# A change to a kernel

A Trainium2 kernel in Tile. Each change is traced through the code before it is run; then its result is given, and at the end why.

## The inputs

From the reference program:

~~~python
D_MODEL = 2048
BATCH = 1
SEQ = 256
DEPTH = 2
HEAD_DIM = 128
REL_HEADS = 8
A_HEADS = REL_HEADS
A_KV_HEADS = 2
A_WINDOW = 128
B_HEADS = 8
C_HEADS = REL_HEADS
C_KV_GROUPS = 2
CMP_BLOCK = 32
CMP_STRIDE = 16
CMP_HIDDEN = 256
SEL_BLOCK = 64
N_SELECT = 8
C_WINDOW = 512
D_HEADS = 8
D_CONV = 4
GDN_CHUNK = 64
NUM_BUCKETS = 32
MAX_DISTANCE = 128
D_FF = 11 * D_MODEL // 4
FFN_CONV = 3
Q_BLOCK = 128
EPS = 1e-6
NEG_INF = -1e30
FORCE_SCORE = 1e9
SCALE = HEAD_DIM ** -0.5
EVEN_WIDTH = (A_HEADS + B_HEADS) * HEAD_DIM
ODD_WIDTH = (C_HEADS + D_HEADS) * HEAD_DIM
EVEN_SPLITS = (A_HEADS * HEAD_DIM, A_KV_HEADS * HEAD_DIM, A_KV_HEADS * HEAD_DIM,
               B_HEADS * HEAD_DIM, B_HEADS * HEAD_DIM, B_HEADS * HEAD_DIM, B_HEADS)
ODD_SPLITS = ((C_HEADS * HEAD_DIM,) + (C_KV_GROUPS * HEAD_DIM,) * 6 + (3 * C_HEADS,)
              + (D_HEADS * HEAD_DIM,) * 3 + (D_HEADS, D_HEADS, D_HEADS * HEAD_DIM))
EVEN_COLS = sum(EVEN_SPLITS)
ODD_COLS = sum(ODD_SPLITS)
~~~

The reference program's inputs, by name, type and shape:

~~~text
x: float32 [1, 256, 2048]
rel_bias: float32 [32, 8]
norm_mix: float32 [2, 2048]
norm_ffn: float32 [2, 2048]
norm_final: float32 [2048]
ev_w_in: float32 [1, 2048, 4616]
ev_b_forget: float32 [1, 8]
ev_sinks: float32 [1, 8]
ev_w_out: float32 [1, 2048, 2048]
od_w_in: float32 [1, 2048, 6696]
od_cmp_pos: float32 [1, 2, 32, 128]
od_cmp_w1: float32 [1, 2, 4096, 256]
od_cmp_w2: float32 [1, 2, 256, 128]
od_conv_w: float32 [1, 4, 3072]
od_a_log: float32 [1, 8]
od_dt_bias: float32 [1, 8]
od_gdn_norm: float32 [1, 128]
od_w_out: float32 [1, 2048, 2048]
ffn_w_up: float32 [2, 2048, 11264]
ffn_conv_w: float32 [2, 3, 5632]
ffn_conv_b: float32 [2, 5632]
ffn_w_down: float32 [2, 5632, 2048]
~~~

## The kernel

This version passes the check below. Parts that the changes do not touch are left out, as marked.

~~~python
from contextlib import ExitStack
import numpy as np
import concourse.bass as bass
import concourse.tile as tile
from concourse import mybir
from concourse._compat import with_exitstack
F32 = mybir.dt.float32
F32R = mybir.dt.float32r
I32 = mybir.dt.int32
AF = mybir.ActivationFunctionType
ALU = mybir.AluOpType
PSUM = bass.MemoryType.PSUM
DRAM = bass.MemoryType.DRAM
T = 256
DM = 2048
KT = 16
DFF = 5632
HT = DFF // 128
HH = HT // 2
SCALE = 128 ** -0.5
EPS = 1e-6
NEG = -1e30
DEPTH = 2
NW = 3
PF = (1,)
WI = 2
YR = 4
S1 = 2
S2 = 4
FO = 4
WF = 1
C1 = 2
C2 = 1
C3 = 3
C4 = 1
WC = 1
WN = 2
WQ = 3
FR = 4
FF = 2
W0 = 5
WP = 2
WE = 4
WT = 4
WS = 3
def _t5_bucket(dist):
    n = np.maximum(dist, 0)
    lr = np.log(np.maximum(n, 1).astype(np.float32) / np.float32(16)) / np.float32(np.log(128 / 16))
    large = np.minimum(16 + (lr * np.float32(16)).astype(np.int32), 31)
    return np.where(n < 16, n, large)
def _pack(parts):
    off, cols, o = {}, [], 0
    for name, a in parts:
        b = np.zeros((128, a.shape[1]), np.float32)
        b[:a.shape[0]] = a
        cols.append(b)
        off[name] = (o, a.shape[1])
        o += a.shape[1]
    return np.ascontiguousarray(np.concatenate(cols, 1)), off
def _consts():
# ... lines 61 to 76 left out
    pj = p % 64
    blk = (p[:, None] // 64) == (p[None, :] // 64)
    lv, lvt = [], []
    for s in (1, 2, 4, 8, 16, 32):
        a, b = pj[:, None], i64[None, :]
        same = (a // (2 * s)) == (b // (2 * s))
        lv.append((same & (a % (2 * s) < s) & (b % (2 * s) >= s)).astype(f))
        lvt.append((same & (a % (2 * s) >= s) & (b % (2 * s) < s)).astype(f))
    q = (np.arange(2)[:, None] * 128 + p[None, :])
    c = np.arange(16)
    cm = np.where((16 * c[None, None, :] + 31 <= q[:, :, None]) & (c < 15)[None, None, :], 0.0, NEG)
    c2, o2 = _pack([
# ... lines 89 to 92 left out
        ("cmask", np.concatenate([cm[0], cm[1]], 1).astype(f)),
        ("bones", blk.astype(f)),
        ("lt", np.concatenate([-lvt[0]] + lvt[1:], 1)),
    ])
    c3, o3 = _pack([
        ("btri", (blk & (p[:, None] <= p[None, :])).astype(f)),
        ("half", np.stack([p < 64, p >= 64], 1).astype(f)),
        ("swap", ((p[:, None] + 64) % 128 == p[None, :]).astype(f)),
# ... lines 101 to 104 left out
_VEC = {}
# ... lines 106 to 110 left out
def trunk(ctx, tc, a, out):
    nc = tc.nc
    V, A, G, P = nc.vector, nc.scalar, nc.gpsimd, nc.tensor
    ctx.enter_context(tc.manual_schedule())
    keep = ctx.enter_context(tc.tile_pool(name="keep", bufs=1))
    tmp = ctx.enter_context(tc.tile_pool(name="tmp", bufs=2))
    psm = ctx.enter_context(tc.tile_pool(name="psm", bufs=3, space=PSUM))
    pss = ctx.enter_context(tc.tile_pool(name="pss", bufs=1, space=PSUM))
    dram = ctx.enter_context(tc.tile_pool(name="dram", bufs=1, space=DRAM))
    def big(tag, shape, dt=F32, name=None):
        return keep.tile(shape, dt, tag=tag, name=name or tag)
    def bank(tag):
        return pss.tile([128, 512], F32, tag=tag, name=tag)
    loads, pieces, sides = [], [], []
    state = {"fr": FR, "nl": 0, "ns": 0, "i": 0}
    wf_tiles, sp_tiles = {}, {}
    def issue_load(l):
        src, n = loads[l]
        t = tmp.tile([128, 2048], F32, tag="wf", name="wf", bufs=3)
        nc.sync.dma_start(t[:, :n], src)
        wf_tiles[l] = t
    def split(i):
        pc = pieces[i]
        t = wf_tiles[pc["load"]]
        w = t[:, pc["off"]:pc["off"] + pc["n"]]
        if pc["native"]:
            sp_tiles[i] = (w, None)
            return
        wh = tmp.tile([128, 1024], F32R, tag="wh", name="wh", bufs=NW)
        wl = tmp.tile([128, 1024], F32R, tag="wl", name="wl", bufs=NW)
        n = pc["n"]
        fr = pc["fr"]
        m = n // fr
        def part(c, e):
            A.copy(wh[:, c], w[:, c])
            e.tensor_tensor(wl[:, c], w[:, c], wh[:, c].bitcast(F32), op=ALU.subtract)
        for q in range(fr):
            frags.append(lambda c=slice(q * m, q * m + m if q < fr - 1 else n),
                         e=G if i > 12 and fr == 4 and q in PF else V: part(c, e))
        sp_tiles[i] = (wh, wl)
    frags = []
    def settle():
        while frags:
            frags.pop(0)()
    def step_sides():
        for s in list(sides):
            s[1] -= 1
            if s[1] > 0 or (s[2] is not None and not s[2]()):
                continue
            advance(s)
    def advance(s):
        try:
            r = next(s[0])
        except StopIteration:
            sides.remove(s)
            s[3] = True
            return
        s[2] = r if callable(r) else None
        s[1] = 0 if callable(r) else r
    def side(gen, now=False):
        s = [gen, 0, None, False]
        if now:
            sides.insert(0, s)
            advance(s)
        else:
            sides.append(s)
        return s
    ready = {}
    def start(fn, ps, key):
        g = fn(ps)
        if g is not None:
            s = side(g, True)
            if key is not None:
                ready[key] = s
    def need(key):
        s = ready.pop(key, None)
        if s is not None:
            drain(s)
    def drain(s):
        while not s[3]:
            if s[2] is not None:
                assert s[2]()
            advance(s)
    pending = []
    norm = {"ready": True}
    def flush():
        if pending and norm["ready"]:
            pending.pop(0)()
    def room(n):
        while len(pending) > n:
            if norm["ready"]:
                flush()
            else:
                step_sides()
    def run():
        while state["i"] < len(pieces):
            i = state["i"]
            while state["ns"] < len(pieces) and state["ns"] < i + NW:
                l = pieces[state["ns"]]["load"]
                while state["nl"] < len(loads) and state["nl"] <= l + 2:
                    issue_load(state["nl"])
                    state["nl"] += 1
                split(state["ns"])
                state["ns"] += 1
            if i < 2:
                settle()
            pc = pieces[i]
            if pc["pre"]:
                pc["pre"]()
            wh, wl = sp_tiles.pop(i)
            pc["mm"](wh, wl)
            settle()
            if pc["after"]:
                pending.append(pc["after"])
                flush()
            state["i"] += 1
    def add_piece(load, off, n, mm, after=None, pre=None, native=False):
        pieces.append(dict(load=load, off=off, n=n, mm=mm, after=after, pre=pre, native=native, fr=state["fr"]))
    def hook():
        if frags:
            frags.pop(0)()
        step_sides()
        flush()
    def f_job(src, nk, rhs, evac, pre=None, key=None, tag=None, one=False):
        box = {}
        k0 = 0
        first = True
        while k0 < nk:
            lk = min(16, nk - k0)
            loads.append((src[:, k0:k0 + lk, :].rearrange("p k c -> p (k c)"), lk * 128))
            l = len(loads) - 1
            o = 0
            while o < lk:
                n = min(8, lk - o)
                kk = k0 + o
                def mm(wh, wl, kk=kk, n=n):
                    if kk == 0:
                        if not tag:
                            room(2)
                        box["ps"] = bank(tag) if tag else psm.tile([128, 512], F32, tag="mm", name="mm")
                    ps = box["ps"]
                    for q in range(n):
                        k = kk + q
                        xb = rhs(k)
                        c = slice(q * 128, (q + 1) * 128)
                        if one:
                            P.matmul(ps[:, 0:256], wh[:, c], xb[:, 0, :], start=k == 0, stop=False)
                            P.matmul(ps[:, 0:256], wh[:, c], xb[:, 1, :], start=False, stop=False)
                            P.matmul(ps[:, 0:256], wl[:, c], xb[:, 0, :], start=False, stop=k == nk - 1)
                        else:
                            P.matmul(ps, wh[:, c], xb.rearrange("p a t -> p (a t)"), start=k == 0, stop=False)
                            P.matmul(ps[:, 256:512], wl[:, c], xb[:, 0, :], start=False, stop=k == nk - 1)
                        if q % 2 or q == n - 1:
                            hook()
                last = k0 + o + n == nk
                add_piece(l, o * 128, n * 128, mm, (lambda: start(evac, box["ps"], key)) if last else None,
                          pre if first else None)
                first = False
                o += n
            k0 += lk
    def v_job(src, ncol, xs, evac, pre=None):
        box = {}
        per = 1024 // ncol
        k0 = 0
        while k0 < KT:
            lk = min(2 * per, KT - k0)
            loads.append((src[:, k0:k0 + lk, :].rearrange("p k c -> p (k c)"), lk * ncol))
            l = len(loads) - 1
            o = 0
            while o < lk:
                n = min(per, lk - o)
                kk = k0 + o
                def mm(wh, wl, kk=kk, n=n):
                    if kk == 0:
                        room(1)
                        box["ps"] = [psm.tile([128, 512], F32, tag="mm", name="mm") for _ in range(2)]
                    for q in range(n):
                        k = kk + q
                        c = slice(q * ncol, (q + 1) * ncol)
                        for b in range(2):
                            ps = box["ps"][b][:, :ncol]
                            xh = xs(k)[:, 0, b * 128:(b + 1) * 128]
                            xl = xs(k)[:, 1, b * 128:(b + 1) * 128]
                            P.matmul(ps, xh, wh[:, c], start=k == 0, stop=False)
                            P.matmul(ps, xl, wh[:, c], start=False, stop=False)
                            P.matmul(ps, xh, wl[:, c], start=False, stop=k == KT - 1)
                    hook()
                last = kk + n == KT
                add_piece(l, o * ncol, n * ncol, mm, (lambda: evac(box["ps"])) if last else None,
                          pre if kk == 0 else None)
                o += n
            k0 += lk
    def load_c(src, pack, tag, parts=128):
        t = big(tag, [128, pack.shape[1]], name=tag)
        nc.sync.dma_start(t, src)
        return t
    ident = c0 = big("c0", [128, 128])
    vec = big("vec", [128, _o])
    ones = big("ones", [128, 128])
    hT = big("hT", [128, KT, T])
    G.memset(ones, 1.0)
    nv = _VEC["g"][1]
    nc.scalar.dma_start(vec[:, :nv], a["vec"][:, :nv])
    A.activation(tmp.tile([128, 2], F32, tag="nv", name="warm")[:, :1], ones[:, :1], AF.Square)
    row = big("row", [128, 32])
    nc.scalar.dma_start(row, bass.AP(tensor=a["row"].tensor, offset=a["row"].offset, ap=[[0, 128], [1, 32]]))
    def vc(name, i, w=1):
        o = _VEC[name][0] + i
        return vec[:, o:o + w]
    def cs(t, pack, name, i=0, w=None, rows=128):
        o, n = pack[1][name]
        return t[:rows, o + i:o + i + (w or n)]
    xhl = big("xhl", [128, KT, 2, T], F32R)
    acc = {}
    def split_x(k, gi):
        g = vc("g", gi * 16 + k)
        A.activation(xhl[:, k, 0], hT[:, k], AF.Copy, scale=g)
        V.scalar_tensor_tensor(xhl[:, k, 1], hT[:, k], g, xhl[:, k, 0].bitcast(F32), op0=ALU.mult, op1=ALU.subtract)
    def squares(k):
        h = hT[:, k]
        if k == 0:
            acc["t"] = tmp.tile([128, T], F32, tag="acc", name="acc", bufs=1)
            A.activation(acc["t"], h, AF.Square)
        else:
            q = tmp.tile([128, T], F32, tag="sq", name="sq", bufs=1)
            A.activation(q, h, AF.Square)
            gadd(acc["t"], acc["t"], q)
        acc["n"] = k + 1
    def gmul(out, x, y):
        G.tensor_tensor(out, x, y, op=ALU.mult)
    def gadd(out, x, y):
        G.tensor_tensor(out, x, y, op=ALU.add)
    def rsqrt(y, v, n, it=3):
        t = tmp.tile([128, 16], F32, tag="rs", name="rs", bufs=2)[:, :n]
        V.tensor_scalar(t.bitcast(I32), v.bitcast(I32), 1, None, op0=ALU.logical_shift_right)
        V.tensor_scalar(y.bitcast(I32), t.bitcast(I32), -1.0, float(0x5f3759df), op0=ALU.mult, op1=ALU.add)
        for _ in range(it):
            yield
            V.scalar_tensor_tensor(t, y, -0.5, y, op0=ALU.mult, op1=ALU.mult)
            V.tensor_tensor(t, t, v, op=ALU.mult)
            V.scalar_tensor_tensor(y, t, 1.5, y, op0=ALU.add, op1=ALU.mult)
    def rsqrt_now(*x):
        for _ in rsqrt(*x):
            pass
    R = {}
    def norm_gen(scaled=False, w=4):
        yield lambda: acc.get("n") == KT
        yield w
        acc["n"] = 0
        ps = bank("s4")
        for b in range(2):
            P.matmul(ps[:, b:b + 1], acc["t"][:, b * 128:(b + 1) * 128], ones[:, 0:1], start=True, stop=True)
        v = tmp.tile([128, 2], F32, tag="nv", name="nv")
        col = tmp.tile([128, 2], F32, tag="rcol", name="rcol")
        V.tensor_scalar(v, ps[:, 0:2], 1.0 / DM, EPS, op0=ALU.mult, op1=ALU.add)
        rsqrt_now(col, v, 2)
        yield 2 * w
        ps = bank("s4")
        for b in range(2):
            P.transpose(ps[:, b * 128:(b + 1) * 128], col[:, b:b + 1].to_broadcast([128, 128]), ident)
        bc = tmp.tile([128, T], F32, tag="rbc", name="rbc", bufs=1)
        A.copy(bc, ps[:, :T])
        R["col"], R["bc"] = col, bc
        if scaled:
            bs = tmp.tile([128, T], F32, tag="rbs", name="rbs", bufs=1)
            A.activation(bs, ps[:, :T], AF.Copy, scale=SCALE)
            R["bs"] = bs
        norm["ready"] = True
    def fsum(ps):
        tb = tmp.tile([128, T], F32, tag="tb", name="tb", bufs=2)
        A.copy(tb, ps[:, T:2 * T])
        yield WF
        t = tmp.tile([128, T], F32, tag="ta", name="ta", bufs=2)
        V.tensor_tensor(t, ps[:, :T], tb, op=ALU.add)
        return t
    def to_res(k, gi, scaled):
        def ev(ps):
            t = yield from fsum(ps)
            e = V if k > 12 else G
            if scaled:
                e.tensor_tensor(t, t, R["bc"], op=ALU.mult)
            e.tensor_tensor(hT[:, k], hT[:, k], t, op=ALU.add)
            if gi == "none":
                return
            y = YR if k < 12 else 2
            yield 4 if scaled else y
            if gi is not None:
                split_x(k, gi)
                yield y
            squares(k)
        return ev
    fin = {}
    def to_out(k):
        g = vc("g", 64 + k)
        def ev(ps):
            if k == 0:
                fin["o"] = big("t16_1", [128, KT, T], name="o")
            o = fin["o"][:, k]
            if k == KT - 1:
                fin["ps"] = fps = bank("s4")
                for b in range(2):
                    P.matmul(fps[:, b:b + 1], acc["t"][:, b * 128:(b + 1) * 128], ones[:, 0:1], start=b == 0, stop=False)
                t = tmp.tile([128, T], F32, tag="ta", name="ta", bufs=2)
                V.tensor_tensor(t, ps[:, :T], R["bc"], op=ALU.mult)
                V.tensor_tensor(t, t, hT[:, k], op=ALU.add)
                q = tmp.tile([128, T], F32, tag="sq", name="sq", bufs=1)
                V.tensor_tensor(q, t, t, op=ALU.mult)
# ... lines 418 to 420 left out
            t = yield from fsum(ps)
            gmul(t, t, R["bc"])
            gadd(hT[:, k], hT[:, k], t)
            yield 3
            squares(k)
            A.activation(o, hT[:, k], AF.Copy, scale=g)
        return ev
    def xk(k):
        need(("x", k))
        return xhl[:, k]
    def hsplit(dst_h, dst_l, ps, eng=None):
        A.copy(dst_h, ps)
        (eng or V).tensor_tensor(dst_l, ps, dst_h.bitcast(F32), op=ALU.subtract)
    def softplus(x, n, name):
        t = [tmp.tile([128, n], F32, tag=f"sp{q}", name=f"sp{q}", bufs=1) for q in range(5)]
        na, e, s, s2, p = t
        V.tensor_scalar(na, x, -1.0, None, op0=ALU.mult)
        V.tensor_tensor(na, na, x, op=ALU.min)
        A.activation(e, na, AF.Exp)
        V.tensor_scalar(s2, e, 2.0, None, op0=ALU.add)
# ... lines 441 to 445 left out
            V.scalar_tensor_tensor(p, p, 1.0 / m, s2, op0=ALU.add, op1=ALU.mult)
        V.scalar_tensor_tensor(p, p, 1.0, s, op0=ALU.add, op1=ALU.mult)
        V.tensor_scalar(e, x, 0.0, None, op0=ALU.max)
        res = tmp.tile([128, n], F32, tag=name, name=name, bufs=1)
        V.scalar_tensor_tensor(res, p, 2.0, e, op0=ALU.mult, op1=ALU.add)
        return res
    cb = big("t16_1", [128, _CB[0].shape[1]], name="cb")
    nc.scalar.dma_start(cb[:32], a["cb"][:32])
    rb = tmp.tile([32, 8], F32, tag="rb", name="rb", bufs=1)
    nc.scalar.dma_start(rb, a["rel_bias"])
    scr = [dram.tile([8, 384], F32, name=f"scr{q}") for q in range(2)]
    def bias_gen():
        yield 6
        ps = bank("s0")
        P.matmul(ps[:8, :384], rb, cs(cb, _CB, "onehot", rows=32), start=True, stop=True)
        brow = []
        for q, m in enumerate(("mask_a", "mask_c")):
            brow.append(tmp.tile([8, 384], F32, tag=f"E{q}", name="brow", bufs=1))
            V.tensor_tensor(brow[q], ps[:8, :384], cs(cb, _CB, m, rows=8), op=ALU.add)
        for q in range(2):
            yield 4
            nc.scalar.dma_start(scr[q], brow[q])
        yield 16
        state["bias"] = True
    def load_bias(q, h, tag):
        t = tmp.tile([128, T], F32, tag=tag, name="bias", bufs=1)
        r = scr[q]
        nc.scalar.dma_start(t, bass.AP(tensor=r.tensor, offset=r.offset + h * 384 + 1, ap=[[1, 128], [1, T]]))
        return t
    def last_keys(t, n):
        return bass.AP(tensor=t.tensor, offset=t.offset + n - 1, ap=[t.ap[0], [-1, n]])
    def small(tag, n, bufs=1):
        return tmp.tile([128, n], F32, tag=tag, name=tag, bufs=bufs)
    def head_gen(h, tags, u, q, k, v, add1, add0, oT, extra=None, sink=None):
        S = bank(tags[0])
        last = extra is None
        P.matmul(S[:, 0:T], q[:, 128:256], k, start=True, stop=last)
        if extra:
            el, er = extra
            P.matmul(S[:, 0:T], el[:, 128:256], er, start=False, stop=True)
        P.matmul(S[:, T:384], q[:, 0:128], k[:, 0:128], start=True, stop=last)
        if extra:
            P.matmul(S[:, T:384], el[:, 0:128], er[:, 0:128], start=False, stop=True)
        yield 2
        E = tmp.tile([128, 512], F32, tag=f"E{u}", name="E", bufs=1)
        mx, nm, sm = (small(f"{n}{u}", 2, 1) for n in ("mx", "nm", "sm"))
        V.tensor_tensor_reduce(E[:, 0:T], S[:, 0:T], add1, 1.0, -3e38, ALU.add, ALU.max, mx[:, 0:1])
        V.tensor_tensor_reduce(E[:, T:384], S[:, T:384], add0, 1.0, -3e38, ALU.add, ALU.max, mx[:, 1:2])
        if sink is not None:
            V.tensor_scalar(nm, mx, sink, -1.0, op0=ALU.max, op1=ALU.mult)
        else:
# ... lines 497 to 499 left out
        A.activation(E[:, T:384], E[:, T:384], AF.Exp, bias=nm[:, 1:2], accum_out=sm[:, 1:2])
        if sink is not None:
            es = small(f"es{u}", 2, 1)
            A.activation(es, nm, AF.Exp, bias=sink)
        yield 2
        if sink is not None:
            V.tensor_add(sm, sm, es)
        V.reciprocal(sm, sm)
# ... lines 508 to 514 left out
        PT = tmp.tile([128, 512], F32, tag=f"PT{u}", name="PT", bufs=1)
        A.copy(PT[:, :384], pt[:, :384])
        yield 4
        po = bank(tags[0])
# ... lines 519 to 522 left out
    def even_mixer():
# ... lines 524 to 541 left out
        lsd = tmp.tile([128, 2, 40], F32, tag="lsd", name="lsd", bufs=1)
        G.memset(lsd, 0.0)
        crow = tmp.tile([40, T], F32, tag="cT0", name="crow", bufs=1)
        def c_gen():
# ... lines 546 to 557 left out
            done["c"] = True
        def ev_q(h):
            def ev(ps):
                t = yield from fsum(ps)
                gmul(qa[:, h], t, R["bs"])
                done["qa"] += 1
            return ev
        def ev_k(g):
            def ev(ps):
                t = yield from fsum(ps)
                gmul(ka[:, g], t, R["bc"])
            return ev
        def ev_vaf(ps):
            for b in range(2):
                A.activation(va[:, b], ps[b][:, :256], AF.Copy, scale=R["col"][:, b:b + 1])
                V.scalar_tensor_tensor(fx[:, b * 8:b * 8 + 8], ps[b][:, 256:264], R["col"][:, b:b + 1], bf,
                                       op0=ALU.mult, op1=ALU.add)
            done["va"] = 1
            side(c_gen())
        def ev_vb(n):
            def ev(ps):
                for b in range(2):
                    A.activation(vb[:, b, n * 512:(n + 1) * 512], ps[b], AF.Copy, scale=R["col"][:, b:b + 1])
                done["vb"] += 1
            return ev
        qk = {}
        def ev_qkb(h, j):
            def ev(ps):
                t = yield from fsum(ps)
                if j == 0:
                    qk[h] = tmp.tile([128, 2, T], F32, tag=f"n{h % 4}", name="qkb", bufs=1)
                gmul(qk[h][:, j], t, R["bs"] if j == 0 else R["bc"])
                done["qb"] += j
            return ev
        def a_gen():
            for h in range(8):
                yield lambda: done["qa"] > h and done["va"] and state.get("bias")
                if h == 0:
                    nxt = load_bias(0, 0, "bias0")
# ... lines 597 to 604 left out
        def ep(h):
            G.tensor_copy(el[h % 2][0:8], ident[0:8, h:h + 1].to_broadcast([8, T]))
            V.tensor_scalar(el[h % 2][32:40], crow[32:40], ident[32:40, 32 + h:33 + h], None, op0=ALU.mult)
        def b_gen():
            nonlocal oB
            for h in range(8):
                yield lambda: done["qb"] > h and done["c"]
                if h == 0:
                    oB = big("t16_1", [128, 8, 2, T], F32R, name="oB")
                    ep(0)
                if h < 7:
                    ep(h + 1)
                yield WQ
                e = el[h % 2]
                yield from head_gen(h, ("s2", "s3"), 1, qk[h][:, 0], qk[h][:, 1],
                                    lambda b: vb[:, b, h * 128:(h + 1) * 128],
                                    causal, causal[:, 128:], oB[:, h], extra=(e, er))
        x = xk
        wF, wV0, wV1 = a["w_evF"], a["w_evV0"], a["w_evV1"]
        blk = iter(range(26))
        for g in range(2):
            f_job(wF[next(blk)], 16, x, ev_k(g))
        for h in range(8):
            f_job(wF[next(blk)], 16, x, ev_q(h), tag={1: "s2", 2: "s3"}.get(h))
            if h == 2:
                v_job(wV0, 264, x, ev_vaf)
        ag = side(a_gen())
        for n in range(2):
            v_job(wV1[n], 512, x, ev_vb(n))
        for h in range(8):
            for j in range(2):
                f_job(wF[next(blk)], 16, x, ev_qkb(h, j))
        bg = side(b_gen())
        wo = a["w_evO"]
        for n in range(16):
            f_job(wo[n, :, 0:8], 8, lambda k: oA[:, k], to_res(n, "none", False),
                  pre=(lambda: drain(ag)) if n == 0 else None)
        state["fr"] = FO
        for n in range(16):
            f_job(wo[n, :, 8:16], 8, lambda k: oB[:, k], to_res(n, 2, False), key=("x", n),
                  pre=(lambda: drain(bg)) if n == 0 else None)
    def ffn(l, gi_next):
        wu, wd = a[f"w_up{l}"], a[f"w_dn{l}"]
        state["fr"] = FF
        def hid(half):
            ts = [big("t8_0", [128, 4, 2, T], F32R, name="hid0"), big("t8_1", [128, 4, 2, T], F32R, name="hid1"),
                  big("t8_2", [128, 4, 2, T], F32R, name="hid2"), big("t16_0", [128, 8, 2, T], F32R, name="hid3"),
                  big("t4", [128, 2, 2, T], F32R, name="hid4")]
            return [t[:, q] for t in ts for q in range(t.shape[1])]
        for half in range(2):
            box = {}
            for jj in range(HH):
                j = half * HH + jj
                def ev_u(ps, jj=jj, half=half, box=box):
                    if jj == 0:
                        box["h"] = hid(half)
                    tb = tmp.tile([128, T], F32, tag="tb", name="tb", bufs=2)
                    A.copy(tb, ps[:, T:2 * T])
                    u = tmp.tile([128, T], F32, tag=f"n{jj % 2}", name="u", bufs=1)
                    V.tensor_tensor(u, ps[:, :T], tb, op=ALU.add)
                    box["u"] = u
                def ev_g(ps, jj=jj, j=j, box=box, half=half):
                    u = box["u"]
                    t = yield from fsum(ps)
                    gp = tmp.tile([128, T + 4], F32, tag=f"E{j % 2}", name="gp", bufs=1)
                    G.memset(gp[:, 0:2], 0.0)
                    gmul(gp[:, 2:T + 2], t, R["bc"])
                    yield 4
                    cw = lambda i: vc("fcw", (l * 3 + i) * HT + j)
                    c = tmp.tile([128, T], F32, tag=f"PT{j % 2}", name="cv", bufs=1)
                    A.activation(c, gp[:, 2:T + 2], AF.Identity, scale=cw(2), bias=vc("fcb", l * HT + j))
                    V.scalar_tensor_tensor(c, gp[:, 1:T + 1], cw(1), c, op0=ALU.mult, op1=ALU.add)
                    V.scalar_tensor_tensor(c, gp[:, 0:T], cw(0), c, op0=ALU.mult, op1=ALU.add)
                    yield 2
                    A.activation(c, c, AF.Silu)
                    gmul(u, u, c)
                    yield 2
                    d = box["h"][jj]
                    hsplit(d[:, 0], d[:, 1], u)
                f_job(wu[2 * j], 16, xk, ev_u)
                f_job(wu[2 * j + 1], 16, xk, ev_g, key=("hid", half, jj))
            def hk(k, half=half, box=box):
                need(("hid", half, k))
                return box["h"][k]
            for n in range(16):
                if half and gi_next is None:
                    f_job(wd[half, n], HH, hk, to_out(n), one=n == KT - 1)
                else:
                    f_job(wd[half, n], HH, hk,
                          to_res(n, gi_next if half else "none", True), key=("x", n) if half else None)
    def start_norm(scaled=False):
        def f():
            norm["ready"] = False
            side(norm_gen(scaled))
        return f
    def last_after(fn):
        pc = pieces[-1]
        prev = pc["after"]
        def f():
            prev()
            fn()
        pc["after"] = f
    def odd_mixer():
        state["fr"] = FR
        c2 = c3 = qc = ksw = vsw = oC = gba = gsb = kc = vcc = sc = w2 = hid = ngh = gd_v = None
        done = {"qc": 0, "cmp": False, "tok": False, "nsa": 0, "xpe": 0}
        inv_done, scan_done, v_done, carry, cnt, oD, xpe = {}, {}, {}, {}, {}, {}, {}
        v4 = lambda t: t.rearrange("p (a b) -> p a b", a=4)
        def setup():
# ... lines 714 to 722 left out
            hid = big("chid", [128, 2, 2, 32])
            kvs = big("t8_2", [128, 2048], name="kvs")
            ksw = kvs[:, 0:1024].rearrange("p (g s t) -> p g s t", g=2, s=2)
            vsw = kvs[:, 1024:2048].rearrange("p (b s c) -> p b s c", b=2, s=2)
# ... lines 727 to 741 left out
            for q in range(2):
                r = rg[:, q * 2048:q * 2048 + 2048]
                for n, o, w in (("Kt", 0, 512), ("bV", 512, 512), ("X", 1536, 256), ("AT", 1792, 256)):
                    gd_v.setdefault(n, []).append(v4(r[:, o:o + w]))
                gd_v.setdefault("vT", []).append(v42(r[:, 1024:1536]))
        k2 = lambda n, i=0, w=None: cs(c2, _C2, n, i, w)
        k3 = lambda n, i=0, w=None: cs(c3, _C3, n, i, w)
        def tok_gen():
# ... lines 750 to 761 left out
            bg = tmp.tile([128, 2, 2, 8], F32, tag="bg", name="bg", bufs=1)
# ... lines 763 to 768 left out
            bx = tmp.tile([128, 2, 2, 8], F32, tag="bx", name="bx", bufs=1)
            V.tensor_copy(bx.rearrange("p b s h -> p (b s h)"), ps[:, :32])
            gp = tmp.tile([128, 4, 4], F32, tag="gpl", name="gpl", bufs=1)
# ... lines 772 to 793 left out
        def ev_v0(ps):
            for b in range(2):
                A.activation(vsw[:, b, 0], ps[b][:, :256], AF.Copy, scale=R["col"][:, b:b + 1])
                V.tensor_scalar(gba[:, b], ps[b][:, 256:296], R["col"][:, b:b + 1], None, op0=ALU.mult)
            side(tok_gen())
        def ev_v1(ps):
            for b in range(2):
                A.activation(vsw[:, b, 1], ps[b][:, :256], AF.Copy, scale=R["col"][:, b:b + 1])
        def ev_cmp(j, g):
            def ev(ps):
                t = yield from fsum(ps)
                tk = tmp.tile([128, T], F32, tag=f"E{g}", name="kcm", bufs=1)
                gmul(tk, t, R["bc"])
                yield 2
                if g == 0:
                    xpe[j] = [tmp.tile([128, 16, 2, 16], F32, tag=f"n{2 * j + q}", name="xpe", bufs=1)
# ... lines 810 to 818 left out
        def cmp_piece(j, q, box={}):
            loads.append((a["cw1"][j, :, q * 8:q * 8 + 8, :].rearrange("p k c -> p (k c)"), 2048))
            def mm(w, _):
                if q == 0:
                    wait_for(lambda: done["xpe"] >= 2 * j + 2)
                box["ps"] = psm.tile([128, 512], F32, tag="mm", name="mm")
                for r in range(2):
                    for g in range(4):
                        p = q * 8 + r * 4 + g
                        P.matmul(box["ps"][g * 32:g * 32 + 32, 0:256],
                                 xpe[j][p // 16][:, p % 16].rearrange("p g c -> p (g c)"),
                                 w[:, (r * 4 + g) * 256:(r * 4 + g + 1) * 256],
                                 start=r == 0, stop=r == 1, tile_position=(0, g * 32))
                hook()
            def after():
                if q == 0:
                    xpe[j, "s"] = tmp.tile([128, T], F32, tag=f"bias{j}", name="cpa", bufs=1)
                    A.copy(xpe[j, "s"], box["ps"][:, 0:256])
                else:
                    V.tensor_tensor(xpe[j, "s"], box["ps"][:, 0:256], xpe[j, "s"], op=ALU.add)
                if q == 3:
                    side(cmp_gen(xpe[j, "s"], j))
# ... lines 841 to 867 left out
        def nsa_gen(u, tag, tE, tP, tC, tB):
# ... lines 869 to 872 left out
            while heads:
# ... lines 874 to 880 left out
                CT = big(tC, [16, T], name="cT") if tC[0] == "g" else tmp.tile([16, T], F32, tag=tC, name="cT", bufs=1)
                yield 2
                for qb in range(2):
                    q = qc[:, h, qb * 128:qb * 128 + 128]
                    n = 128 * (qb + 1)
                    S = bank(tag)
# ... lines 887 to 897 left out
                    E = tmp.tile([128, 512], F32, tag=tE, name="En", bufs=1)
# ... lines 899 to 921 left out
                    PT = tmp.tile([128, 512], F32, tag=tP, name="PTn", bufs=1)
# ... lines 923 to 936 left out
        def ev_conv(h, s):
            p, hh = divmod(h, 2)
            def ev(ps):
                if hh == 0 and s == 2:
                    wait_for(lambda: p < 2 or v_done.get(p - 2))
                return conv(ps)
            def conv(ps):
                kq, vT = gd_v["kq"][p], gd_v["vT"][p % 2]
                t = yield from fsum(ps)
                gp = tmp.tile([128, T + 4], F32, tag=("E0", "E1", "n2")[s], name="gp", bufs=1)
# ... lines 947 to 950 left out
                c = tmp.tile([128, T], F32, tag=("PT0", "PT1", "n3")[s], name="cv", bufs=1)
# ... lines 952 to 964 left out
        def ev_z(h):
            p, hh = divmod(h, 2)
            def ev(ps):
                wait_for(lambda: scan_done.get(p) and (h or len(scan_done) == 4))
                if h == 0:
                    oD["t"] = big("t16_1", [128, 8, 2, T], F32R, name="oD")
                return zz(ps)
            def zz(ps):
                t = yield from fsum(ps)
                z = tmp.tile([128, T], F32, tag=f"E{1}", name="z", bufs=1)
                gmul(z, t, R["bc"])
                yield 2
                th = tmp.tile([128, T], F32, tag="sq", name="th", bufs=1)
# ... lines 978 to 990 left out
        def inv_gen(p, ta, tb):
            yield lambda: cnt.get(p, 0) == 6 and done["tok"] and (p < 2 or scan_done.get(p - 2))
            K, vT = gd_v["kq"][p], gd_v["vT"][p % 2]
            S_ = lambda n: sc[n][:, p]
# ... lines 995 to 1010 left out
            for w, t in enumerate((tk, tq)):
                for c in range(4):
                    sq = tmp.tile([128, 128], F32, tag="gsq", name="gsq", bufs=1)
# ... lines 1014 to 1027 left out
            rg = tmp.tile([128, 8, 64], F32, tag="gsq", name="grg", bufs=1)
# ... lines 1029 to 1036 left out
            D = big("g0", [128, 4, 64], name="gD")
# ... lines 1038 to 1048 left out
            M = big("g1", [128, 4, 64], name="gM")
            V.tensor_tensor(M, v4(pr[:, 256:512]), D, op=ALU.mult)
            gmul(M, M, bc4(k2("strict")))
            U = big("g2", [128, 4, 64], name="gU")
            AT = gd_v["AT"][p % 2]
# ... lines 1054 to 1057 left out
            X = gd_v["X"][p % 2]
# ... lines 1059 to 1062 left out
            def pairmm(ps, l, r):
                for c in range(4):
                    for e in range(2):
                        q = slice(e * 64, e * 64 + 64)
                        P.matmul(ps[q, c], l[q, c], r[q, c], start=True, stop=True)
            def part(t, h, s):
                if h is None:
                    return t.rearrange("p c (g s) -> p c g s", s=s)
                return t.rearrange("p c (g t s) -> p c g t s", t=2, s=s)[:, :, :, h]
# ... lines 1072 to 1075 left out
            L = big("g1", [128, 4, 64], name="gL")
            A.copy(L, v4(pl[:, 0:256]))
            lv = lambda i_: bc4(k2("lt", i_ * 64, 64))
            Ls = tmp.tile([128, 4, 64], F32, tag="gLs", name="gLs", bufs=1)
            gmul(Ls, L, lv(1))
            yield 2
            XT = big("g0", [128, 4, 64], name="gXT")
            V.tensor_tensor(XT, L, lv(0), op=ALU.mult)
            V.tensor_tensor(XT, XT, bc4(k2("id2")), op=ALU.add)
            for i_ in range(1, 6):
# ... lines 1086 to 1089 left out
                Y = big("g2", [128, 4, 64], name="gY")
                A.copy(Y, py)
                if i_ < 5:
                    Ls = tmp.tile([128, 4, 64], F32, tag="gLs", name="gLs", bufs=1)
# ... lines 1094 to 1104 left out
        def scan_gen(p, ta, tb):
            yield lambda: inv_done.get(p)
            K, Kt, bV, X, AT, sR, so = carry.pop(p)
            S_ = lambda n: sc[n][:, p]
            St = None
            ss = small("gss", 4, 1)
            O = gd_v["O"][p]
            yield 2
            for c in range(4):
                if c:
# ... lines 1115 to 1119 left out
                    Rr = tmp.tile([128, 128], F32, tag="gR", name="gR", bufs=1)
                    V.scalar_tensor_tensor(Rr, pq[:, 0:128], sR[:, c:c + 1], bV[:, c], op0=ALU.mult, op1=ALU.add)
                    qs = tmp.tile([128, 128], F32, tag="gqs", name="gqs", bufs=1)
# ... lines 1123 to 1130 left out
                vn = tmp.tile([128, 128], F32, tag="gvn", name="gvn", bufs=1)
                A.copy(vn, pv[:, 0:128])
                yield WS
                if c < 3:
# ... lines 1135 to 1138 left out
                    Sn = tmp.tile([128, 2, 128], F32, tag="gS", name="gS")
# ... lines 1140 to 1156 left out
                sqo = tmp.tile([128, 128], F32, tag="gqs", name="gsqo", bufs=1)
# ... lines 1158 to 1175 left out
            OT = O.rearrange("p a (b c) -> p a b c", b=2)
# ... lines 1177 to 1179 left out
        wF = a["w_odF"]
        def ev_kk(s, g):
            def ev(ps):
                t = yield from fsum(ps)
                gmul(ksw[:, g, s], t, R["bc"])
            return ev
        def ev_qc(h):
            def ev(ps):
                t = yield from fsum(ps)
                gmul(qc[:, h], t, R["bs"])
                done["qc"] += 1
            return ev
        def inv_chain():
            for p in range(4):
                yield from inv_gen(p, "s0", "s1")
        def scan_chain():
            for p in range(4):
                yield from scan_gen(p, "s2", "s3")
        heads = list(range(8))
        nsa = []
        def start_gdn():
            side(inv_chain())
            side(scan_chain())
        def start_nsa():
            nonlocal qc
            qc = big("t8_1", [128, 8, T], name="qc")
            for q in ((0, "s0", "n0", "n2", "g0", "bias0"), (1, "s1", "n1", "n3", "g1", "bias1"),
                      (2, "s2", "E0", "PT0", "g2", "gLs")):
                nsa.append(side(nsa_gen(*q)))
        def wait_for(c):
            while not c():
                step_sides()
        def f_next(n, ev, **kw):
            f_job(wF[n], 16, x, ev, **kw)
        kcmp, vcmp, ksel, kwin, qcb, qkv, zb = 0, 2, 4, 6, 8, 16, 40
        for h in range(8):
# ... lines 1216 to 1233 left out
        f_next(qcb + 7, ev_qc(7))
        wo = a["w_odO"]
        def od(k):
            need(("z", k))
            return oD["t"][:, k]
        for n in range(16):
            f_job(wo[n, :, 8:16], 8, od, to_res(n, "none", False))
        state["fr"] = FO
        for n in range(16):
            f_job(wo[n, :, 0:8], 8, lambda k: oC[:, k], to_res(n, 3, False), key=("x", n),
                  pre=(lambda: wait_for(lambda: done["nsa"] == 8)) if n == 0 else None)
    late = [(c0, a["c0"]), (vec[:, nv:], a["vec"][:, nv:])]
    sqs = [big("t8_0", [128, 8, T], name="sqs"), big("t8_1", [128, 8, T], name="sqs")]
    def first_gen():
        f = lambda t: t.rearrange("p a t -> p (a t)")
        s = [f(sqs[q // 2][:, 4 * (q % 2):4 * (q % 2) + 4]) for q in range(4)]
        for q in range(4):
            h = f(hT[:, 4 * q:4 * q + 4])
            if q % 2:
                V.tensor_mul(s[q], h, h)
            else:
                A.activation(s[q], h, AF.Square)
            if q % 2:
                G.tensor_tensor(s[q - 1], s[q - 1], s[q], op=ALU.add)
            yield S1
        yield S2
        V.tensor_add(s[0], s[0], s[2])
        yield 2
        V.tensor_add(s[0][:, 0:512], s[0][:, 0:512], s[0][:, 512:1024])
        acc["t"] = tmp.tile([128, T], F32, tag="acc", name="acc", bufs=1)
        V.tensor_add(acc["t"], s[0][:, 0:256], s[0][:, 256:512])
        yield W0
        acc["n"] = KT
    def boot(gi):
        src, n = loads[0]
        wf_tiles[0] = t = tmp.tile([128, 2048], F32, tag="wf", name="wf", bufs=3)
        state["nl"] = 1
        h = n // 2
        def lx(q):
            nc.sync.dma_start(hT[:, 4 * q:4 * q + 4], a["x"][:, 4 * q:4 * q + 4])
        def sx(q):
            for k in range(4 * q, 4 * q + 4):
                split_x(k, gi)
        lx(0)
        nc.sync.dma_start(t[:, :h], src[:, :h])
        lx(1)
        lx(2)
        nc.sync.dma_start(t[:, h:n], src[:, h:n])
        lx(3)
        issue_load(1)
        state["nl"] = 2
        for d, s in late:
            nc.sync.dma_start(d, s)
        sx(0)
        split(0)
        settle()
        sx(1)
        sx(2)
        split(1)
        settle()
        sx(3)
        state["ns"] = 2
    side(first_gen())
    side(bias_gen())
    start_norm(True)()
    even_mixer()
    last_after(start_norm())
    ffn(0, 1)
    last_after(start_norm(True))
    odd_mixer()
    last_after(start_norm())
    ffn(1, None)
    boot(0)
    run()
    fps = fin["ps"]
    for b in range(2):
        P.matmul(fps[:, b:b + 1], fin["sq"][:, b * 128:(b + 1) * 128], ones[:, 0:1], start=False, stop=b == 1)
    v = tmp.tile([128, 2], F32, tag="nv", name="nv")
    col = tmp.tile([128, 2], F32, tag="rcol", name="rcol")
# ... lines 1313 to 1317 left out
    bs = tmp.tile([128, T], F32, tag="rbc", name="bs", bufs=1)
    A.copy(bs, bc)
    o = fin["o"]
    wide = lambda t, n: t[:, None, :].to_broadcast([128, n, T])
    for q, (k, n) in enumerate(((0, 1), (1, 3), (4, 4), (8, 5))):
        V.tensor_tensor(o[:, k:k + n], o[:, k:k + n], wide(bc, n), op=ALU.mult)
        (nc.scalar, nc.sync)[q % 2].dma_start(out[:, k:k + n], o[:, k:k + n])
        if q == 0:
            gmul(o[:, 13:16], o[:, 13:16], wide(bs, 3))
        if q == 2:
            nc.scalar.dma_start(out[:, 13:16], o[:, 13:16])
def _fblk(w):
    k, n = w.shape
    return np.ascontiguousarray(w.reshape(k // 128, 128, n // 128, 128).transpose(2, 1, 0, 3))
def _vblk(w):
    k, n = w.shape
    return np.ascontiguousarray(w.reshape(k // 128, 128, n).transpose(1, 0, 2))
def _layout(i):
    f = lambda n: np.asarray(i[n])
    d = {}
    d["x"] = np.ascontiguousarray(f("x")[0].T.reshape(KT, 128, T).transpose(1, 0, 2))
    d["c0"], d["c1"], d["cb"], d["c2"] = _C0[0], _C1[0], _CB[0], _C2[0]
    d["c3"] = _C3[0]
# ... lines 1341 to 1348 left out
    w = f("ev_w_in")[0]
    qa, ka, va, qb, kb, vb, fg = np.split(w, np.cumsum((1024, 256, 256, 1024, 1024, 1024))[:6], axis=1)
    qk = np.stack([qb.reshape(DM, 8, 128), kb.reshape(DM, 8, 128)], 2).reshape(DM, 2048)
    d["w_evF"] = _fblk(np.concatenate([ka, qa, qk], 1))
# ... lines 1353 to 1355 left out
    w = f("od_w_in")[0]
    (qc, kcmp, vcmp, ksel, vsel, kwin, vwin, gates, qd, kd, vd, beta, al, z) = np.split(
        w, np.cumsum((1024,) + (256,) * 6 + (24,) + (1024,) * 3 + (8, 8)), axis=1)
    qkv = np.stack([m.reshape(DM, 8, 128) for m in (qd, kd, vd)], 2).reshape(DM, 3072)
# ... lines 1360 to 1371 left out
def _build(arrays):
    import concourse.bacc as _bacc
    nc = _bacc.Bacc("TRN2", target_bir_lowering=False, num_devices=1)
    aps = {n: nc.dram_tensor(f"in_{n}_dram", v.shape, mybir.dt.from_np(v.dtype), kind="ExternalInput").ap()
           for n, v in arrays.items()}
    out = nc.dram_tensor("out_0_dram", (128, KT, T), F32, kind="ExternalOutput").ap()
    with tile.TileContext(nc) as tc:
        trunk(tc, aps, out)
    return nc
def kernel(**inputs):
    from concourse.bass_utils import run_bass_kernel_spmd as _run
    arrays = _layout(inputs)
    nc = _build(arrays)
    r = _run(nc, [{f"in_{n}_dram": v for n, v in arrays.items()}], core_ids=[0])
    o = np.asarray(r.results[0]["out_0_dram"])
    return np.ascontiguousarray(o.transpose(1, 0, 2).reshape(DM, T).T)[None]
~~~

## The check

Each version is built for the chip and then run in the instruction-level simulator with its race detector on. The run must end, and the outputs must be finite and agree with the reference within bounds. A version can fail by a data race, a semaphore race, a deadlock, NaN or inf, wrong values, a read of memory that it has not written, or a refusal by the build. The simulator fills memory that was never written with NaN and refuses most reads of bytes that still belong to an earlier tile. Tile gives a tile its slot at its first write; tiles of one tag take their slots in the order in which the code first writes them, while other ready work may be reordered; a deadlock over slots is found when the kernel is built.

## Change 1, to the kernel above

~~~diff
--- before.py
+++ after.py
@@ -43,6 +43,7 @@
 WE = 4
 WT = 4
 WS = 3
+WARM = 9
 def _t5_bucket(dist):
     n = np.maximum(dist, 0)
     lr = np.log(np.maximum(n, 1).astype(np.float32) / np.float32(16)) / np.float32(np.log(128 / 16))
@@ -126,12 +127,27 @@
     wf_tiles, sp_tiles = {}, {}
     def issue_load(l):
         src, n = loads[l]
+        if callable(src):
+            wf_tiles[l] = src()
+            return
         t = tmp.tile([128, 2048], F32, tag="wf", name="wf", bufs=3)
         nc.sync.dma_start(t[:, :n], src)
         wf_tiles[l] = t
     def split(i):
         pc = pieces[i]
         t = wf_tiles[pc["load"]]
+        if "parts" in pc:
+            wh = tmp.tile([128, 1024], F32R, tag="wh", name="wh", bufs=NW)
+            wl = tmp.tile([128, 1024], F32R, tag="wl", name="wl", bufs=NW)
+            for k in pc["rows"]:
+                frags.append(lambda k=k: split_x(k, 0))
+            for o, c, n, e in pc["parts"]:
+                def piece(o=o, c=c, n=n, e=e):
+                    A.copy(wh[:, c:c + n], t[:, o:o + n])
+                    e.tensor_tensor(wl[:, c:c + n], t[:, o:o + n], wh[:, c:c + n].bitcast(F32), op=ALU.subtract)
+                frags.append(piece)
+            sp_tiles[i] = (wh, wl)
+            return
         w = t[:, pc["off"]:pc["off"] + pc["n"]]
         if pc["native"]:
             sp_tiles[i] = (w, None)
@@ -212,17 +228,16 @@
                     state["nl"] += 1
                 split(state["ns"])
                 state["ns"] += 1
-            if i < 2:
-                settle()
             pc = pieces[i]
             if pc["pre"]:
                 pc["pre"]()
             wh, wl = sp_tiles.pop(i)
             pc["mm"](wh, wl)
             settle()
-            if pc["after"]:
-                pending.append(pc["after"])
-                flush()
+            for fn in pc["after"] if isinstance(pc["after"], list) else [pc["after"]]:
+                if fn:
+                    pending.append(fn)
+                    flush()
             state["i"] += 1
     def add_piece(load, off, n, mm, after=None, pre=None, native=False):
         pieces.append(dict(load=load, off=off, n=n, mm=mm, after=after, pre=pre, native=native, fr=state["fr"]))
@@ -300,6 +315,29 @@
                           pre if kk == 0 else None)
                 o += n
             k0 += lk
+    def boot_job(src, evacs, rhs, bring):
+        box = {}
+        nb = len(evacs)
+        for c in range(4):
+            loads.append((lambda c=c: bring(c), nb * 512))
+            for q in range(2):
+                def mm(wh, wl, c=c, q=q):
+                    if c == q == 0:
+                        box["ps"] = [psm.tile([128, 512], F32, tag="mm", name="mm") for _ in range(nb)]
+                    for j in range(nb):
+                        ps = box["ps"][j]
+                        for r in range(2):
+                            k = 4 * c + 2 * q + r
+                            w = slice((2 * j + r) * 128, (2 * j + r + 1) * 128)
+                            xb = rhs(k)
+                            P.matmul(ps, wh[:, w], xb.rearrange("p a t -> p (a t)"), start=k == 0, stop=False)
+                            P.matmul(ps[:, 256:512], wl[:, w], xb[:, 0, :], start=False, stop=k == KT - 1)
+                        hook()
+                last = c == 3 and q == 1
+                add_piece(len(loads) - 1, 0, nb * 256, mm,
+                          [lambda j=j: start(evacs[j], box["ps"][j], None) for j in range(nb)] if last else None)
+                pieces[-1]["rows"] = range(4 * c + 2 * q, 4 * c + 2 * q + 2)
+                pieces[-1]["parts"] = [(j * 512 + q * 256, j * 256, 256, G if j == 1 else V) for j in range(nb)]
     def load_c(src, pack, tag, parts=128):
         t = big(tag, [128, pack.shape[1]], name=tag)
         nc.sync.dma_start(t, src)
@@ -455,7 +493,7 @@
     nc.scalar.dma_start(rb, a["rel_bias"])
     scr = [dram.tile([8, 384], F32, name=f"scr{q}") for q in range(2)]
     def bias_gen():
-        yield 6
+        yield 34
         ps = bank("s0")
         P.matmul(ps[:8, :384], rb, cs(cb, _CB, "onehot", rows=32), start=True, stop=True)
         brow = []
@@ -621,10 +659,9 @@
                                     causal, causal[:, 128:], oB[:, h], extra=(e, er))
         x = xk
         wF, wV0, wV1 = a["w_evF"], a["w_evV0"], a["w_evV1"]
-        blk = iter(range(26))
-        for g in range(2):
-            f_job(wF[next(blk)], 16, x, ev_k(g))
-        for h in range(8):
+        blk = iter(range(3, 26))
+        boot_job(wF[0:3], [ev_k(0), ev_k(1), ev_q(0)], lambda k: xhl[:, k], lambda c: bring(c, wF))
+        for h in range(1, 8):
             f_job(wF[next(blk)], 16, x, ev_q(h), tag={1: "s2", 2: "s3"}.get(h))
             if h == 2:
                 v_job(wV0, 264, x, ev_vaf)
@@ -1243,55 +1280,52 @@
             f_job(wo[n, :, 0:8], 8, lambda k: oC[:, k], to_res(n, 3, False), key=("x", n),
                   pre=(lambda: wait_for(lambda: done["nsa"] == 8)) if n == 0 else None)
     late = [(c0, a["c0"]), (vec[:, nv:], a["vec"][:, nv:])]
+    wf3 = big("t8_2", [128, 2048], name="wf3")
     sqs = [big("t8_0", [128, 8, T], name="sqs"), big("t8_1", [128, 8, T], name="sqs")]
     def first_gen():
         f = lambda t: t.rearrange("p a t -> p (a t)")
         s = [f(sqs[q // 2][:, 4 * (q % 2):4 * (q % 2) + 4]) for q in range(4)]
+        yield 24
         for q in range(4):
             h = f(hT[:, 4 * q:4 * q + 4])
             if q % 2:
                 V.tensor_mul(s[q], h, h)
+                G.tensor_tensor(s[q - 1], s[q - 1], s[q], op=ALU.add)
             else:
                 A.activation(s[q], h, AF.Square)
-            if q % 2:
-                G.tensor_tensor(s[q - 1], s[q - 1], s[q], op=ALU.add)
-            yield S1
-        yield S2
+            yield 1
+        yield 3
         V.tensor_add(s[0], s[0], s[2])
-        yield 2
+        yield 1
         V.tensor_add(s[0][:, 0:512], s[0][:, 0:512], s[0][:, 512:1024])
         acc["t"] = tmp.tile([128, T], F32, tag="acc", name="acc", bufs=1)
         V.tensor_add(acc["t"], s[0][:, 0:256], s[0][:, 256:512])
-        yield W0
+        yield 2
         acc["n"] = KT
+    def bring(c, src):
+        if c < 3:
+            t = tmp.tile([128, 2048], F32, tag="wf", name="wf", bufs=3)
+        else:
+            t = wf3
+        w = t[:, 0:1536].rearrange("p (j x) -> p j x", j=3)
+        for q in range(2) if c == 0 else (None,):
+            k, n = (4 * c, 4) if q is None else (2 * q, 2)
+            nc.sync.dma_start(hT[:, k:k + n], a["x"][:, k:k + n])
+            nc.sync.dma_start(w[:, :, (k % 4) * 128:(k % 4 + n) * 128],
+                              src[0:3, :, k:k + n, :].rearrange("j p k c -> p j (k c)"))
+        return t
     def boot(gi):
-        src, n = loads[0]
-        wf_tiles[0] = t = tmp.tile([128, 2048], F32, tag="wf", name="wf", bufs=3)
-        state["nl"] = 1
-        h = n // 2
-        def lx(q):
-            nc.sync.dma_start(hT[:, 4 * q:4 * q + 4], a["x"][:, 4 * q:4 * q + 4])
-        def sx(q):
-            for k in range(4 * q, 4 * q + 4):
-                split_x(k, gi)
-        lx(0)
-        nc.sync.dma_start(t[:, :h], src[:, :h])
-        lx(1)
-        lx(2)
-        nc.sync.dma_start(t[:, h:n], src[:, h:n])
-        lx(3)
-        issue_load(1)
-        state["nl"] = 2
+        dummy = bank("s4")
+        for _ in range(WARM):
+            P.matmul(dummy[:, 0:128], ones, ones, start=True, stop=True)
+        for c in range(4):
+            issue_load(c)
         for d, s in late:
             nc.sync.dma_start(d, s)
-        sx(0)
-        split(0)
-        settle()
-        sx(1)
-        sx(2)
-        split(1)
-        settle()
-        sx(3)
+        state["nl"] = 4
+        for i in range(2):
+            split(i)
+            settle()
         state["ns"] = 2
     side(first_gen())
     side(bias_gen())
~~~

### Trace

1. Hunks in order.
- `WARM = 9`: a constant.
- `issue_load`: a callable source supplies its own tile.
- `split`: a "parts" branch with tags `wh`/`wl`. It puts `split_x` and subtracts (V, or G for j == 1) into `frags`.
- `run`: the `settle()` for i < 2 goes away; `after` may be a list.
- `boot_job`: three `psm` banks at once, 8 pieces, one `hook()` per j.
- `bias_gen`: first yield 6 becomes 34 (bank s0).
- `even_mixer`: ka0, ka1, qa0 go through `boot_job`; heads 1 to 7 keep `f_job`.
- `wf3` on tag t8_2. `first_gen` starts with `yield 24` and has new spacings.
- `bring`: x and weight DMAs. `boot`: nine warm matmuls in s4, four loads, splits 0 and 1.

2. Do the load shapes and offsets agree? `w` is [128, 3, 512] over 1536 columns. For c=0 the two halves write columns 0:256 and 256:512 of each j; for c>0 one DMA writes all 512. Piece q reads `j * 512 + q * 256`, 256 wide, into `j * 256`. The matmul slice `(2 * j + r) * 128` covers that block, with k = 4c+2q+r. For c=3, q=1, j=2 the source is 1280:1536, inside what was written. This closes.

3. Is `xhl` written before the matmul that reads it? Rows 2i and 2i+1 belong to piece i's frags, ahead of its weight parts. Pieces 0 and 1 settle in `boot`. At i=0 piece 2 is queued, and `settle()` after `pc["mm"]` empties the list. Piece 7 is split at i=5. This closes, so the removed early settle costs nothing.

4. Slots of `wf`: loads 0 to 2 hold the three slots and load 3 is `wf3`. Load 4 is issued at i=2, when ns=4 has load 2 and `nl <= 4`. Load 0's readers, the splits of pieces 0 and 1, are already emitted. Load 5 follows at l=3 and replaces load 1, read by pieces 2 and 3, settled by i=1. The `wf3` reads end with split(7). Users of t8_2 in `even_mixer` are left out, so nothing is concluded there.

5. Warm matmuls: `ones` is memset by G; both operands are fp32 in SBUF, and the output is 128 columns of one bank. Bank s4 is next taken by `norm_gen`. In `boot_job` the first full-bank matmul has start at k==0, and the low part adds to 256:512. The Trainium skill's PSUM page says that the first flag clears the bits of the whole bank; each group has its own bank. This closes.

6. When does the norm become ready? `norm["ready"]` is False from `start_norm(True)()`. The boot pieces make 8 × 3 = 24 hooks. `first_gen` is first advanced at hook 1 and yields 24, so it runs again at hook 25 (q=0), then 26, 27 and 28 (q=3). Hook 29 yields 3, hook 32 yields 1, hook 33 yields 2, and hook 35 sets `acc["n"] = KT`. `norm_gen` comes later in `sides`, so at hook 35 its condition holds and it yields 4. At hook 39 it issues the sum matmuls and yields 8. Ready comes at step 47.

7. How far is the piece stream by then? Heads 1 and 2 use tags s2 and s3, so `if not tag: room(2)` is skipped. Each has two pieces with 4 hooks: 24 + 8 + 8 = 40 hooks. Then `v_job(wV0, ...)` starts with `room(1)`. Pending holds ev_k(0), ev_k(1), ev_q(0), ev_q(1), ev_q(2), five entries, since `flush()` did nothing while not ready. `room` calls `step_sides()` seven times, reaching 47, and then flushes four entries in a row with no `step_sides()` between them.
In the old version ready comes earlier: squares at hooks 1, 3, 5, 7, then 9, 13, 15, 20, 24, 32. Hook 32 falls in head 1's job (8 hooks a job, four jobs), and afterwards each hook flushes one entry after a step. The burst is therefore new.

8. What do four flushes emit? Each `start` calls `side(g, True)`, which does `sides.insert(0, s)` and advances to `yield WF`. Emitted are `A.copy(tb, ps[:, T:2 * T])` for k0, k1, q0, q1, that is tb#1 to tb#4. Tag `tb` has `bufs=2`. So tb#3 needs tb#1 or tb#2 released, and tb#4 needs one more release after that. The only reader of each is `V.tensor_tensor(t, ps[:, :T], tb, op=ALU.add)`, which is not yet emitted. Could the V reads simply run later and free the slots? That depends on their order.

9. Order of the reads: `insert(0, ...)` leaves `sides` = [q1, q0, k1, k0, ...]. The next `step_sides()` comes in the hook after the v job's first matmuls and walks the list from the front. It emits the adds for q1 (reads tb#4), q0 (tb#3), k1 (tb#2), k0 (tb#1), each first-writing a tile of tag `ta`, also `bufs=2`.
- Add q1 waits for the copy into tb#4.
- That copy is first-written after tb#3 by tag order.
- tb#3 waits for the release of tb#1 or tb#2, hence for add k0 or add k1.
- Adds k1 and k0 first-write the third and fourth `ta` tiles, and first writes of one tag keep code order, so both stand behind add q1.
The chain closes on itself.

10. Could reordering of ready work break it? Adds k1 and k0 have their `tb` data ready, but their `ta` tiles are later in the tag than q1's, so they may not go ahead. In V's own queue, which `tc.manual_schedule()` keeps in the order of the code, they are behind as well. The `psm` banks add to it: all three (k0, k1, q0) are held until those adds, while the v job's first matmul wants one.

11. Remaining places. The `bias_gen` delay: its first run is hook 1, and after 34 more it resumes at hook 35, in bank s0, before `a_gen`, which waits on `state.get("bias")`. `sqs` is written at hooks 25 to 28, while all evacuations are held back until 47, so no evacuation into t8_0 or t8_1 comes before it. `late` loads c0, used as `ident`, well before step 47.

12. Weighing: loads, splits and accumulation close. The slot cycle over `tb` and `ta` after `room(1)` follows from fixed counts, with seven steps between hook 40 and readiness, and does not depend on timing. The forecast is a deadlock over slots, found while the kernel is built.

Verdict before the run: it deadlocks (chance of passing: 8 in 100).

### Result

The version deadlocked.

~~~text
DeadlockException: Deadlock detected!
Tile mm_519 (needed by I-521, InstMatmult from kernel.py::309) is waiting for a slot of tag 'mm' (without tag= or offset=, a tile's tag is its name) of pool 'psm' (bufs=3); all of that tag's slots are held by mm_159, mm_160, mm_161.
Tile tb_515 (needed by I-516, InstTensorCopy from kernel.py::419) is waiting for a slot of tag 'tb' (without tag= or offset=, a tile's tag is its name) of pool 'tmp' (bufs=2); all of that tag's slots are held by tb_511, tb_513.
Tile wf_592 (needed by I-593, InstDMACopy from kernel.py::134) is waiting for a slot of tag 'wf' (without tag= or offset=, a tile's tag is its name) of pool 'tmp' (bufs=3); all of that tag's slots are held by wf_354, wf_416, wf_499.
If the tiles on a line above must be live at the same time, raise bufs= for their tag or give some of them another tag.
  line 1418, in kernel: nc = _build(arrays)
  line 1412, in _build: with tile.TileContext(nc) as tc:
~~~

## Trying a fix

Steps 7 to 9 found it. `tb_511` and `tb_513` are the copies of ka0 and ka1, `tb_515` is qa0's, and `mm_519` is the v job's bank behind `mm_159` to `mm_161`. `room` must step the sides between flushes, whatever the readiness count.

~~~diff
--- before.py
+++ after.py
@@ -217,4 +217,6 @@
             if norm["ready"]:
                 flush()
+                if len(pending) > n:
+                    step_sides()
             else:
                 step_sides()
~~~

With `WF = 1`, the step after each of the first three flushes emits that entry's add and multiply, which frees its `tb`, `ta` and `mm` slots. The fourth copy then finds a free `tb`, and its add comes at the next hook. A burst of one flush is unchanged. The risk is a second fault in left-out users of `t8_2`, or later jobs whose sides move by three steps. That weighs less than the closed cycle. Chance of passing: 82 in 100.

The patched version passed the check.

The run confirms that steps between the flushes break the slot cycle, and it bears out no fault over `t8_2`; it was not run on a chip. The patch cures the fault and gives up three back-to-back flushes. "`room` must step the sides" is too strong: by the counts, readiness at any of hooks 25 to 38 would also serve, untested. At hook 39 it would not: k1 in hook 40, q0 at the end of the piece and q1 in `room` would then be flushed with no step between, and their adds would come in reverse. The list loop in `run` can still flush three entries with no step, if the norm is ready by then.

## Why change 1 failed

The deciding rule is that a queue of evacuations may emit only as many first writes of a tag in a row as the tag has slots, unless the readers that free them come between, or come later in an order in which the readers of the earlier tiles do not stand behind those of the later ones. The check's text gives the order of first writes, and the code gives `bufs=2` for `tb` and the reversed order of the adds.

The kernel before the change had the same `room`, but was ready at hook 32. It flushed k0 in that hook and k1 at the end of the same piece, two copies for two slots, and q0 only after the next step.

On a chip. The build stops while the instructions are being ordered, so no program exists and nothing reaches a chip.

The trace in hindsight. The forecast was right. Steps 7 to 9 decided it: the seven steps, the four flushes and the reversed adds. The message bears them out, and its line on tag `mm` bears out the bank remark in step 10.

Step 11 is false in "`sqs` is written at hooks 25 to 28": the adds into `s[0]` write it again at hooks 32 and 33. That is still before step 47, so its conclusion stands. Step 7 is loose on the old version: hook 32 flushes one entry, and `run` flushes another at the end of that piece with no step between. That makes two copies, which `bufs=2` allows, so the burst of four is still new.

The message prints no line for `ta`, so that part of the cycle rests on the code. Step 4 left the later users of t8_2 open; the failing result does not settle them, but the patched version keeps `wf3` on that tag and passed the check.

To carry over. When a change delays the event that lets queued evacuations start, count how many the next drain loop flushes without a step between, and compare that with the `bufs` of the tag each one first writes and with the order in which the readers that free it are emitted.
